# A change to a kernel

A Trainium2 kernel in raw Bass. Each change is traced through the code before it is run; then its result is given, and at the end why.

## The inputs

From the reference program:

~~~python
D_MODEL = 2048
BATCH = 1
SEQ = 256
DEPTH = 2
N_MIXERS = 4
HEAD_DIM = 128
GROUP_WIDTH = D_MODEL // N_MIXERS
MIX_WIDTH = N_MIXERS * GROUP_WIDTH
N_HEADS = GROUP_WIDTH // HEAD_DIM
Q_BLOCK = 128
ROPE_THETA = 10000.0
RMS_EPS = 1e-6
NEG_INF = -1e30
CMP_LEN = 32
CMP_STRIDE = 16
CMP_HIDDEN = HEAD_DIM
SEL_LEN = 64
SEL_TOPN = 16
WINDOW = 512
FORCED_BONUS = 1e6
MLA_Q_RANK = 384
MLA_KV_RANK = 128
MLA_NOPE = 128
MLA_ROPE = 64
MLA_V = 128
IN_WIDTH = sum(width for _, width in IN_SPLITS)
DEPTH_2 = 1
HEAD_DIM_2 = 64
A_HEADS = 8
A_WIDTH = A_HEADS * HEAD_DIM_2
DILATED_PAIRS = ((128, 1), (512, 4), (2048, 16))
B_WIDTH = 512
CONV_WIDTH = 31
C_Q_HEADS = 16
C_KV_HEADS = 2
C_WIDTH = C_Q_HEADS * HEAD_DIM_2
C_WINDOW = 128
MIX_WIDTH_2 = A_WIDTH + B_WIDTH + C_WIDTH
IN_WIDTHS = (A_WIDTH, A_WIDTH, A_WIDTH,
             B_WIDTH, B_WIDTH,
             C_WIDTH, C_KV_HEADS * HEAD_DIM_2, C_KV_HEADS * HEAD_DIM_2)
IN_WIDTH_2 = sum(IN_WIDTHS)
BLOCK = 128
EPS = 1e-6
def setup_inputs(seed=0):
    out = dict(first_inputs(seed))
    for name, value in second_inputs(seed + 1).items():
        if name != "x":
            out[name + "_2"] = value
    return out
def setup_inputs(seed=0):
    import zlib
    import numpy as np
    out = dict(_drawn_inputs(seed))
    spreads = {}
    factors = {'nsa_cmp_pos_k': 22.356,
     'nsa_cmp_pos_v': 6.719,
     'mla_q_norm_g': 8.0,
     'mla_kv_norm_g': 7.518,
     'norm1_g_2': 8.0,
     'a_q_g_2': 8.0,
     'a_k_g_2': 8.0,
     'conv_b_2': 25.149,
     'conv_ln_g_2': 45.393,
     'conv_ln_b_2': 43.131,
     'c_q_g_2': 8.0,
     'c_k_g_2': 8.0,
     'c_sinks_2': 149.316,
     'norm2_g_2': 6.082}
    for name, (base, spread) in spreads.items():
        noise = np.random.default_rng([zlib.crc32(name.encode()), seed]).standard_normal(out[name].shape)
        drawn = base * np.exp(spread * noise) if base else spread * noise
        out[name] = jnp.asarray(drawn.astype(out[name].dtype))
    for name, factor in factors.items():
        out[name] = (out[name] * factor).astype(out[name].dtype)
    return out
~~~

## The kernel

This version passes the check below. Parts that the changes do not touch are left out, as marked.

~~~python
from contextlib import ExitStack
import numpy as np
import concourse.bass as bass
from concourse import mybir
P = 128
F32 = mybir.dt.float32
F32R = mybir.dt.float32r
BF16 = mybir.dt.bfloat16
ALU = mybir.AluOpType
ACT = mybir.ActivationFunctionType
AX = mybir.AxisListType.X
LAYERS = 2
DM = 2048
T = 256
# ... lines 15 to 18 left out
H = 4
HD = 128
# ... lines 21 to 28 left out
GN = 512
# ... lines 30 to 32 left out
PARTS = 8
# ... lines 34 to 54 left out
GROUPS_2 = (
    ("c_q0", ((2560, 512),), "t"),
    ("c_kv", ((3584, 256),), "t"),
    ("b_u", ((1536, 512),), "t"),
    ("b_gate", ((2048, 512),), "t"),
    ("c_q1", ((3072, 512),), "t"),
    ("a_q", ((0, 512),), "t"),
    ("a_k", ((512, 512),), "t"),
# ... lines 63 to 70 stand in the diff
        self.weight, self.pieces, self.kts, self.layout = weight, pieces, kts, layout
        self.pair, self.operand, self.ktiles, self.first, self.last = pair, operand, ktiles, first, last
        self.n = sum(w for _, w in pieces)
        self.after_mid = None
        self.after = None
# ... lines 76 to 88 left out
    units = [Unit("cmp_w1", ((0, 4 * HD),), (2 * j, 2 * j + 1), "cmp", None, "cmp",
                  CMP_STRIDE, j == 0, j == CMP_STRIDE // 2 - 1) for j in range(CMP_STRIDE // 2)]
# ... lines 91 to 94 left out
    units = [output_unit("w_out", g, pair, 7) for g in range(DM // GN) for pair in range(8)]
    units[6].after_mid = NG * 2
# ... lines 97 to 101 left out
    early, both = (4, 5, 6, 7), (4, 5, 6, 7, 0, 1)
# ... lines 103 to 114 left out
LAYER_SLOTS = with_compress_units(slots_of(input_units("w_in", GROUPS))) + output_slots()
# ... lines 116 to 123 left out
def unit_of_2(slot, n):
    return sum(len(s) for s in SLOTS_2[:slot]) + n
# ... lines 126 to 132 left out
    at, off = {}, base
# ... lines 134 to 235 left out
def build(nc, d, out):
    with ExitStack() as ctx:
        at, end = pages(-(-nc.sbuf_base // 64) * 64)
        assert end <= nc.sbuf_usable_end, (end, nc.sbuf_usable_end)
        def sb(name, shape, dt=F32, where=None):
# ... lines 241 to 252 left out
        ident_b = sb("ident_b", [P, P], BF16)
        tri_up = sb("tri_up", [P, P])
        neg_tri = sb("neg_tri", [P, P])
        causal_b = sb("causal_b", [P, P], BF16)
# ... lines 257 to 263 left out
        one, minus_one, eps, minus_half, inv_512 = cols(1), cols(1), cols(1), cols(1), cols(1)
# ... lines 265 to 269 left out
        neg_max, den, factor = cols(8), cols(8), cols(8)
# ... lines 271 to 292 left out
        qrT = sb("qrT", [P, 3, T])
# ... lines 294 to 323 left out
        prob2, probT2 = sb("prob2", [P, 1536]), sb("probT2", [P, 1536])
# ... lines 325 to 330 left out
        mask_c = sb("mask_c", [P, 384], BF16)
        log_count = sb("log_count", [P, 384])
        count_hi, count_lo, ident_r = sb("count_hi", [P, 384], F32R), sb("count_lo", [P, 384], F32R), sb("ident_r", [P, P], F32R)
# ... lines 334 to 340 left out
        psum = ctx.enter_context(nc.psum_tensor("psum", [P, 8, 512], F32))
        acc = [psum[:, 0:2, :], psum[:, 2:4, :]]
        accf = [a.rearrange("p b c -> p (b c)") for a in acc]
        st = psum[:, 4:8, :].rearrange("p b c -> p (b c)")
# ... lines 345 to 354 left out
        def s(name):
            if name not in named:
                named[name] = sem(name)
            return named[name]
        consts_loaded = sem("consts_loaded")
        masks_loaded = sem("masks_loaded")
        x_first, raw_first, first_high, first_low = sem("x_first"), sem("raw_first"), sem("first_high"), sem("first_low")
# ... lines 362 to 393 left out
        operands = {"x": (xh, xl), "mix": (mh, ml), "mix2": (mh2, ml2), "act": (ah, al)}
# ... lines 395 to 425 left out
        def load_unit(sp, place, n, unit, src):
# ... lines 427 to 439 left out
            sp.dma_start(buffer[:, 0:len(unit.kts), 0:w], src(unit, c0, w)).then_inc(loaded, 16)
        def split_high(place, n, unit):
            act = nc.scalar
            buffer, loaded, count = raw_buffer(place, n, unit)
            act.wait_ge(loaded, count)
            act.wait_ge(unit_used, place.units + n + 1)
            k = len(unit.kts)
            act.activation(wh[:, n % SPLIT_SLOTS, 0:k, 0:unit.n], buffer[:, 0:k, 0:unit.n],
                           ACT.Copy).then_inc(hi_done, 1)
# ... lines 449 to 456 left out
        def multiply(place, n, unit, operand=None, pieces=None):
# ... lines 458 to 485 left out
            for kk, kt in enumerate(unit.kts):
# ... lines 487 to 498 left out
                else:
                    for j in range(H):
                        o = accf[unit.pair][:, j * T:(j + 1) * T]
                        f = slice(j * P, (j + 1) * P)
                        pe.matmul(o, hi_w[:, f], ah_[:, kt, :], start=first and j % 2 == 0, stop=False,
                                  skip_group_check=True)
                        pe.matmul(o, lo_w[:, f], ah_[:, kt, :], start=False, stop=False, skip_group_check=True)
                        ins = pe.matmul(o, hi_w[:, f], al_[:, kt, :], start=False, stop=last,
                                        skip_group_check=True)
# ... lines 508 to 529 left out
            mid()
            dve.drain().then_inc(dve_mid_done, 1)
        def nothing():
            pass
        def score_places():
# ... lines 535 to 546 stand in the diff
                nc.tensor.matmul(o, q(h, blk), k(h)[:, 0:n], start=opens, stop=False, skip_group_check=True)
        def pe_scores(q, k):
            pe_full_scores(q, k)
            return pe_causal_masks()
        def pe_transpose_probs(p):
# ... lines 552 to 556 left out
        def pe_values(terms, o, width=HD):
            pe = nc.tensor
            for h in range(4):
                for blk in range(TB):
# ... lines 561 to 565 left out
                    for i, (a, b) in enumerate(prods):
                        ins = pe.matmul(o(h, blk), a, b, start=i == 0, stop=i == len(prods) - 1,
                                        skip_group_check=True)
# ... lines 569 to 571 left out
        def act_softmax(place, name, p):
            act = nc.scalar
            act.wait_ge(s(name + "_max"), place.once)
# ... lines 575 to 585 left out
        def dve_softmax_sum(place, name):
            dve = nc.vector
            dve.wait_ge(s(name + "_exp"), place.once)
# ... lines 589 to 599 left out
        def bc(ap, n):
            return ap.unsqueeze(2).to_broadcast([ap.shape[0], ap.shape[1], n])
        def over(ap, m):
            return ap.unsqueeze(1).to_broadcast([ap.shape[0], m, ap.shape[1]])
# ... lines 604 to 614 left out
        def dve_rope(src, dst, tmp, cos, sin, m, half, parts=P):
# ... lines 616 to 625 left out
        def pool_rstd(count, name, parts, sums=sq_sums, rstd=rstd):
# ... lines 627 to 629 left out
            for part, width in parts:
                pool.tensor_scalar(out=sums[:, part], in0=sums[:, part], scalar1=1.0 / width, scalar2=EPS,
                                   op0=ALU.mult, op1=ALU.add).then_inc(s(name + "_ms"), 1)
# ... lines 633 to 651 left out
        def wait_x(eng, name, updates, b):
            if name == "pre" and updates == 0:
                eng.wait_ge(x_loaded[b], 16)
            else:
                eng.wait_ge(x_ready, BLOCKS * (updates - 1) + b + 1)
        def act_norm(name, scratch, updates, tb):
            act = nc.scalar
            for b in range(BLOCKS if updates <= LAYERS else 1):
                wait_x(act, name, updates, b)
            act.activation(scratch[:, :], x[:, tb, :], ACT.Square, accum_out=x_sums[:, tb:tb + 1])
            act.drain().then_inc(s(name + "_sums"), 1)
# ... lines 663 to 672 left out
        def pe_turn_block(name, updates, b):
            if b == 0:
                if updates:
                    nc.tensor.wait_ge(s("x_half"), updates)
                else:
                    nc.tensor.wait_ge(x_first, 16)
            else:
                wait_x(nc.tensor, name, updates, b)
            for i, ins in enumerate(turn_x(range(4 * b, 4 * b + 4), all_banks, x_column(4 * b))):
                ins.then_inc(s(name + "_turned"), 1)
                if b == 0 and i == 0:
                    yield
                    wait_x(nc.tensor, name, updates, b)
# ... lines 686 to 688 left out
        def x_low(kt, src):
            return nc.vector.scalar_tensor_tensor(out=xl[:, kt, :], in0=src, scalar=norm_g[:, kt:kt + 1],
                                                  in1=xh[:, kt, :].bitcast(F32), op0=ALU.mult, op1=ALU.subtract)
        def act_operand(place, name, part):
            nc.scalar.wait_ge(s(name + "_turned"), PARTS * (place.once - 1) + part + 1)
            for kt in (2 * part, 2 * part + 1):
                ins = x_high(kt, all_banks[:, x_column(kt):x_column(kt) + T])
            ins.then_inc(s(name + "_high"), 1)
        def dve_operand(place, name, part):
            nc.vector.wait_ge(s(name + "_high"), PARTS * (place.once - 1) + part + 1)
            for kt in (2 * part, 2 * part + 1):
# ... lines 700 to 702 left out
        def act_first(place, name, updates, scratch, units):
            nc.scalar.wait_ge(norm_g_loaded, 16 * (updates + 1))
            if updates:
                act_operand(place, name, 0)
                act_operand(place, name, 1)
            else:
# ... lines 709 to 711 left out
                act.wait_ge(s(name + "_turned"), 1)
                x_high(0, all_banks[:, x_column(0):x_column(0) + T])
                x_high(1, all_banks[:, x_column(1):x_column(1) + T]).then_inc(s(name + "_high"), 1)
                act.wait_ge(raw_loaded[0], 16)
                act.activation(wh[:, 0, 1, :], raw[:, 0, 1, :], ACT.Copy).then_inc(hi_done, 1)
# ... lines 717 to 727 stand in the diff
            def operand(n):
                dve_operand(place, name, n)
            def split(n):
                split_low(place, n, units[n])
            if not updates:
# ... lines 733 to 745 left out
                for n in range(2, PARTS):
# ... lines 747 to 767 left out
        def pe_idle_products(n, wide=True):
            for _ in range(n):
# ... lines 770 to 772 left out
                else:
                    nc.tensor.matmul(acc[0][:, 0, 0:P], ident[:, :], ident[:, :], start=True, stop=True,
                                     skip_group_check=True)
        def pe_first_operand(place, name, n, updates):
            if n < PARTS:
# ... lines 778 to 784 left out
                nc.tensor.wait_ge(s(name + "_operand"), PARTS * (place.once - 1) + n + 1)
# ... lines 786 to 815 left out
        def act_mix_high(place, name, hi, kt0, bank):
            nc.scalar.activation(hi[:, kt0:kt0 + 4, :].rearrange("p k t -> p (k t)"),
                                 st[:, bank * 512:bank * 512 + 1024], ACT.Copy).then_inc(s(name + "_mix_high"), 1)
        def dve_mix_low(place, name, hi, lo, kt0, bank):
            nc.vector.wait_ge(s(name + "_mix_high"), place.once)
            nc.vector.tensor_tensor(out=lo[:, kt0:kt0 + 4, :].rearrange("p k t -> p (k t)"),
                                    in0=st[:, bank * 512:bank * 512 + 1024],
# ... lines 823 to 842 left out
        def _(sp):
            def layer_src(l):
                return lambda unit, c0, w: weight_src(unit, l, c0, w)
            sp.dma_start(ident[:, :], d["c_ident"]).then_inc(ident_loaded, 16)
            def load_x(c0, c1, loaded):
                sp.dma_start(x[:, :, c0:c1], d["x"][0].rearrange("(b p) n -> p b n", p=P)[:, :, c0:c1])\
# ... lines 849 to 856 stand in the diff
                place = in_layer(l)
                for n in load_order():
                    if l == 0 and n in (2, 3, 4):
                        load_x((n - 1) * GN, n * GN, x_loaded[n - 1])
# ... lines 861 to 864 left out
                    if l == 0 and n == PARTS - 1:
# ... lines 866 to 872 left out
            with sp.Fori(0, FFN_STEPS) as i:
                place = ffn_place(i)
                for n, unit in enumerate(gate_up_units()):
                    load_unit(sp, place, n, unit, lambda unit, c0, w: rows(unit.weight, 0).rearrange(
                        "(t p) n -> p t n", p=P)[:, unit.kts[0]:unit.kts[-1] + 1, bass.ds(i * GN, GN)])
            with sp.Fori(0, 2) as i:
                place = down_place(i)
                for g in range(2):
                    for j, unit in enumerate(down_units(g)):
                        load_unit(sp, place, g * DOWN_UNITS + j, unit, lambda unit, c0, w: rows(unit.weight, 0).rearrange(
# ... lines 883 to 891 left out
        def _(pool):
# ... lines 893 to 898 left out
            for l in range(LAYERS):
# ... lines 900 to 919 left out
                pool.wait_ge(s("pre_turned"), PARTS * place.once)
# ... lines 921 to 927 left out
                pool.wait_ge(s("pre_operand"), PARTS * place.once)
# ... lines 929 to 936 left out
                pool.wait_ge(s("post_sums"), place.once)
# ... lines 938 to 954 left out
            pool.wait_ge(s("first2_turned"), PARTS)
            load(conv_raw[0:TAPS, :], d["conv_w_2"][0, :, :], block2_loads)
            pool_norm(place, "first2")
            pool.wait_ge(s("first2_operand"), PARTS)
# ... lines 959 to 974 left out
        def _(pe):
# ... lines 976 to 978 left out
            for l in range(LAYERS):
                place = in_layer(l)
                def mla_turn_latents():
# ... lines 982 to 990 left out
                    pe.wait_ge(layer_loads, 16 * LAYER_LOADS * place.once)
# ... lines 992 to 1018 left out
                def nsa_compress_hidden():
                    n_rows = 2 * CMP_ROWS
                    for i in range(2):
                        for half in range(2):
                            part = cmp_sum[0:n_rows, (2 * half + i) * HD:(2 * half + i + 1) * HD]
                            ins = pe.matmul(st[:, 1536 + 16 * i:1536 + 16 * (i + 1)], part,
                                            cmp_pick[0:n_rows, 2 * i + half, :], start=half == 0, stop=half == 1,
                                            skip_group_check=True)
                    return ins
                def fox_sums():
                    o = st[:, 1280:1280 + T]
                    for first, which, table in ((True, 0, tri_up[:, :]), (True, 0, None), (False, 1, tri_up[:, :])):
                        dst = o[:, 0:P] if table is not None and first else o[:, P:T]
                        ins = pe.matmul(dst, fox_col[:, which, :], one.to_broadcast([P, P]) if table is None else table,
                                        start=first, stop=True, skip_group_check=True)
                    return ins
                def nsa_compress_out():
                    pe.wait_ge(w2_loaded, 32 * place.once)
                    pe.matmul(st[0:NCMP, 1536:1536 + HD], hidT[:, 0:NCMP], w2[:, 0, :], start=True, stop=True,
                              skip_group_check=True)
                    return pe.matmul(st[:, 1536 + HD:1536 + 2 * HD], hid_v[:, :, :].rearrange("p h n -> p (h n)"),
                                     w2[:, 1, :], start=True, stop=True, skip_group_check=True)
# ... lines 1041 to 1051 left out
                            ins = pe.transpose(st[:, j * T + tb * P:j * T + (tb + 1) * P], rope_out[:, tb, j, :],
                                               ident[:, :])
                    return ins
                def mla_scores():
                    pe_full_scores(lambda h, blk: qnT[:, h, blk * P:(blk + 1) * P], lambda h: knT[:, h, :])
                    def rope_product(h, blk):
                        half = slice(64 * (h // 2), 64 * (h // 2) + 64)
# ... lines 1059 to 1070 stand in the diff
                    for blk in range(TB):
                        for h in range(H):
                            pe.matmul(place(blk, h), qkT[:, h, blk * P:(blk + 1) * P], kcT[:, :],
                                      start=blk == 0 and h == 0, stop=False, skip_group_check=True)
                    masks = cmp_mask_b[:, :].rearrange("p (b n) -> p b n", b=TB).unsqueeze(2)
                    return pe.matmul(st[:, 1536:1536 + TB * H * NCMP].rearrange("p (b h n) -> p b h n", b=TB, h=H),
                                     ident_b[:, :], masks.to_broadcast([P, TB, H, NCMP]), start=False, stop=True,
                                     skip_group_check=True)
# ... lines 1079 to 1083 left out
                def sb_scores():
                    for h in range(H):
                        pe.matmul(st[:, h * T:(h + 1) * T], sb_kT[:, h, 0:P], sb_qT[:, h, :],
                                  start=h % 2 == 0, stop=True, skip_group_check=True)
                        pe.matmul(st[:, 1024 + h * P:1024 + (h + 1) * P], sb_kT[:, h, P:T], sb_qT[:, h, P:T],
                                  start=h == 0, stop=True, skip_group_check=True)
                def sb_decays():
                    for h in range(H):
                        k0, k1 = st[:, h * T:(h + 1) * T], st[:, 1024 + h * P:1024 + (h + 1) * P]
                        sp1 = prob[:, 1024 + h * P:1024 + (h + 1) * P]
                        for o, lhsT, rhs in ((k0, neg_tri[:, :], prob[:, h * T:(h + 1) * T]),
                                             (k0[:, P:T], minus_one.to_broadcast([P, P]), sp1),
                                             (k1, neg_tri[:, :], sp1)):
                            pe.matmul(o, lhsT, rhs, start=False, stop=True, skip_group_check=True)
                    for h in range(H):
                        for o in (st[:, h * T:h * T + P], st[:, 1024 + h * P:1024 + (h + 1) * P]):
                            ins = pe.matmul(o, ident_b[:, :], strict_t_b[:, :], start=False, stop=True,
                                            skip_group_check=True)
# ... lines 1102 to 1109 left out
                def nsa_values():
                    def o(h, blk):
                        return st[:, h * 512 + blk * HD:h * 512 + (blk + 1) * HD]
                    for blk in range(TB):
                        for h in range(H):
                            rows_ = slice(32 * h, 32 * h + NCMP)
                            pe.matmul(o(h, blk), pcT[rows_, blk, :], v_cmp[rows_, :], start=blk == 0, stop=False,
                                      skip_group_check=True)
# ... lines 1118 to 1126 left out
                def fox_all_scores():
                    for h, blk, o, n, opens in score_places():
                        pe.matmul(o, fox_qT[:, h, blk * P:(blk + 1) * P], fox_kT[:, h, 0:n], start=opens, stop=False,
                                  skip_group_check=True)
# ... lines 1131 to 1172 left out
                                           ident[:, :])
                return ins
            def turn_pairs(src, bank):
                for j in range(4):
                    for tb in range(TB):
                        ins = pe.transpose(st[:, bank * 512 + j * T + tb * P:bank * 512 + j * T + (tb + 1) * P],
                                           src[:, tb, j * P:(j + 1) * P], ident[:, :])
                return ins
            def small_scores(qT, kT, first, mask):
                def place_product(parity, i, blk, start):
                    c = 2 * parity + i
                    half = slice(64 * parity, 64 * parity + 64)
                    c0, n = (c * T, T) if blk else (1024 + c * P, P)
                    j = first + 2 * i + parity
                    pe.matmul(st[:, c0:c0 + n], qT[half, j // 2, blk * P:(blk + 1) * P], kT(j)[half, 0:n],
                              start=start, stop=False, skip_group_check=True)
                for i in range(2):
                    place_product(0, i, 0, i == 0)
# ... lines 1191 to 1211 stand in the diff
                return st[64 * parity:64 * parity + 64, 1536:2048].rearrange("p (i t) -> p i t", i=2)
            def c_scores(group, first):
                return small_scores(cqT, lambda j: ckT[:, group, :], first, c_masks)
            def c_values(group):
                for kb in range(TB):
                    for parity in (0, 1):
                        o, c0 = value_rows(parity), (1024 + 2 * parity * P if kb else 2 * parity * T)
                        n = P if kb else T
                        rhs = probT2[:, c0:c0 + 2 * n].rearrange("p (i t) -> p i t", i=2)
                        ins = pe.matmul(o[:, :, P:T] if kb else o, cv[:, kb, 64 * group:64 * group + 64], rhs,
                                        start=kb == 0, stop=kb == 1, skip_group_check=True)
                return ins
            def a_scores(first):
                return small_scores(aqT, lambda j: akT[:, j // 2, :], first, a_masks)
            def a_values(first):
                for kb in range(TB):
                    for i in range(2):
                        for parity in (0, 1):
                            j, c = first + 2 * i + parity, 2 * parity + i
                            o, c0 = value_rows(parity)[:, i, :], (1024 + c * P if kb else c * T)
                            ins = pe.matmul(o[:, P:T] if kb else o, av[:, kb, 64 * j:64 * j + 64],
                                            probT2[:, c0:c0 + (P if kb else T)], start=kb == 0 and i == 0,
                                            stop=kb == 1, skip_group_check=True)
# ... lines 1235 to 1333 left out
        def _(act):
            act.sem_inc(act_mid_done, 1)
            after_unit, after_signal = {}, {}
            act.wait_ge(ident_loaded, 16)
            act.activation(hid_pos, ident[:, 0:2], ACT.Copy)
            class Splits:
# ... lines 1340 to 1342 left out
                def next(self):
                    n, self.n = self.n, self.n + 1
                    split_high(self.place, n, self.units[n])
                    after_unit.get(n, nothing)()
# ... lines 1347 to 1365 left out
            for l in range(LAYERS):
                place = in_layer(l)
                act_first(place, "pre", l, xn, LAYER_SLOTS[0] + LAYER_SLOTS[1])
                def latent_squares():
                    act.wait_ge(s("latents"), place.once)
# ... lines 1371 to 1376 left out
                def latents_turned():
                    act.wait_ge(layer_loads, 16 * LAYER_LOADS * place.once)
# ... lines 1379 to 1397 left out
                def small_nonlinear():
                    act.wait_ge(s("small_group"), place.once)
# ... lines 1400 to 1406 left out
                def compressed_exp():
                    act.wait_ge(s("cmp_shifted"), place.once)
# ... lines 1409 to 1420 left out
                def biased_features(name, dst, b0):
                    act.wait_ge(s(name + "_scaled"), place.once)
                    for h in range(H):
                        act.activation(dst[:, h, :], dst[:, h, :], ACT.Identity, bias=col_bias[:, b0 + h:b0 + h + 1])
                def act_gate(name):
                    act.wait_ge(s(name + "_gate"), place.once)
# ... lines 1427 to 1435 left out
                def ahead_of_last():
                    next_splits(l)
                    act.wait_ge(s("first_rows"), place.once)
# ... lines 1439 to 1441 left out
                splits = Splits(place, LAYER_SLOTS)
                slots_with_mids(splits, LAYER_SLOTS, {
# ... lines 1444 to 1448 left out
                    8: lambda: (hidden_silu(),
                                scaled(qrT[:, 0:2, :].rearrange("p h t -> p (h t)"), st[:, 0:512], MLA_SCALE)),
# ... lines 1451 to 1471 left out
                for tb in range(TB):
                    act.activation(tmp2[:, tb, 0:n], acc[pair][:, tb, 0:n], ACT.Square, scale=x_rstd[:, tb:tb + 1])
            def head_squares(name, pair, n):
                squares(pair, n)
# ... lines 1476 to 1485 stand in the diff
                    for h in range(4):
                        part = prob2[:, base + h * n:base + (h + 1) * n]
                        act.activation(part, part, ACT.Copy, scale=factor[:, blk * 4 + h:blk * 4 + h + 1])
            def out_high(name, kt0):
                act.activation(mh2[:, kt0:kt0 + 2, :].rearrange("p k t -> p (k t)"), st[:, 1536:2048], ACT.Copy)\
                    .then_inc(s(name + "_out_high"), 1)
# ... lines 1492 to 1494 left out
            def conv_gate_sigmoid():
                for tb in range(TB):
                    ins = act.activation(tmp2[:, tb, :], acc[1][:, tb, :], ACT.Sigmoid, scale=x_rstd[:, tb:tb + 1])
                ins.then_inc(s("b_gate2"), 1)
# ... lines 1499 to 1514 left out
            def final_x_high(kts):
                act.wait_ge(norm_g_loaded, 16 * (LAYERS + 2))
                for kt in kts:
                    ins = x_high(kt, st[:, x_column(kt) - 2048:x_column(kt) - 2048 + T])
                ins.then_inc(s("second3_high"), 1)
            def last_x_high():
                for part in range(2):
                    act.wait_ge(s("second3_turned"), part + 1)
                    for k in (2 * part, 2 * part + 1):
                        kt = EARLY_KT + k
                        ins = x_high(kt, st[:, x_column(kt) - 2048:x_column(kt) - 2048 + T])
                    ins.then_inc(s("second3_high"), 1)
# ... lines 1527 to 1533 stand in the diff
                0: lambda: (act.activation(ident_r[:, :], ident[:, :], ACT.Copy), act.wait_ge(block2_loads, 16 * BLOCK2_LOADS),
                            act.activation(count_hi[:, :], log_count[:, :], ACT.Copy).then_inc(s("count_hi2"), 1)),
                1: lambda: (head_squares("cq02", 0, 512),
                            act.activation(flat(conv_wT[:, :, :]), st[:, 1536:1536 + 4 * TAPS], ACT.Copy)),
# ... lines 1538 to 1557 stand in the diff
            ffn_split(3)
            def act_turned(i):
                act.activation(flat(ah[:, :, :])[:, bass.ds((i - 1) * 1024, 1024)], st[:, 0:1024], ACT.Copy)\
                    .then_inc(ffn_high, 1)
            def gate_part():
# ... lines 1563 to 1565 left out
            def ffn_step(i, first):
                pl = ffn_place(i)
                for n, unit in enumerate(units):
                    if not (first and n < SLOT_UNITS):
                        split_high(pl, n, unit)
                    if n == SLOT_UNITS and first:
                        last_x_high()
                    elif n == SLOT_UNITS + 1 and first:
                        for tb in range(TB):
                            act_norm("second3", xn3, LAYERS + 1, tb)
                    elif n == 3 and not first:
                        act_mid(pl, -1, 0, nothing)
                    elif n == 7:
                        act_mid(pl, 0, FFN_SLOT_ENDS[0], nothing if first else lambda: act_turned(i))
                    elif n == 11:
# ... lines 1581 to 1584 left out
            for i in range(2):
                pl = down_place(i)
                for n, unit in enumerate(down_units(0) + down_units(1)):
                    split_high(pl, n, unit)
# ... lines 1589 to 1598 left out
        def _(dve):
            def tt(out_, in0, in1, op):
                return dve.tensor_tensor(out=out_, in0=in0, in1=in1, op=op)
# ... lines 1602 to 1605 left out
            after_unit, after_signal = {}, {}
# ... lines 1607 to 1612 left out
            def update_x(layers):
                def update(b):
                    if layers:
                        dve.wait_ge(s("post_rstd"), layers)
                        parts = 1 if b else 2
                        for part in range(parts):
# ... lines 1619 to 1624 left out
                            ins.then_inc(x_ready if part == parts - 1 else s("x_half"), 1)
# ... lines 1626 to 1634 left out
            class Splits:
# ... lines 1636 to 1638 left out
                def next(self):
                    n, self.n = self.n, self.n + 1
                    split_low(self.place, n, self.units[n])
                    after_unit.get(n, nothing)()
# ... lines 1643 to 1662 left out
            for l in range(LAYERS):
# ... lines 1664 to 1670 left out
                def biased(g, parts):
                    dve.wait_ge(bias_loaded, 16 * ((place.once - 1) * BIAS_TOTAL + bias_after[g]))
# ... lines 1673 to 1676 left out
                def latents():
# ... lines 1678 to 1683 left out
                    dve.wait_ge(s("pre_rstd"), TB * place.once)
# ... lines 1685 to 1687 left out
                    dve.wait_ge(s("mla_rstd"), place.once)
# ... lines 1689 to 1701 left out
                def compressed_blocks():
                    dve.tensor_copy(rope_in_m[:, :, 0:4, :].rearrange("p b h c -> p b (h c)"),
                                    st[:, 1024:1536].rearrange("p (b n) -> p b n", b=TB))
                    dve.wait_ge(s("cmp_high"), place.once)
# ... lines 1706 to 1720 left out
                def small_group():
# ... lines 1722 to 1736 left out
                    dve.wait_ge(s("small_nonlinear"), place.once)
# ... lines 1738 to 1777 left out
                def compressed_softmax():
# ... lines 1779 to 1785 left out
                    dve.wait_ge(s("cmp_exp"), place.once)
# ... lines 1787 to 1793 left out
                def sb_softplus():
                    dve.wait_ge(s("sb_softplus"), place.once)
# ... lines 1796 to 1801 left out
                def gate_probs(which):
# ... lines 1803 to 1805 left out
                    p1 = prob[:, 0:1024].rearrange("p (h k) -> p h k", h=H)
                    p0 = prob[:, 1024:1536].rearrange("p (h k) -> p h k", h=H)
                    tt(p1, p1, bc(factor[:, 4:8], T), ALU.mult)
                    tt(p0, p0, bc(factor[:, 0:4], P), ALU.mult)
                def gate(name, g):
# ... lines 1811 to 1813 left out
                    dve.wait_ge(s(name + "_gate_silu"), place.once)
# ... lines 1815 to 1817 left out
                def output_group(g):
                    dve.wait_ge(s("y_squares"), 4 * (place.once - 1) + g + 1)
                    dve.wait_ge(post_g_loaded, 16 * place.once)
# ... lines 1821 to 1827 left out
                def close_layer():
                    dve.wait_ge(s("y_squares"), 4 * place.once)
# ... lines 1830 to 1832 left out
                splits = Splits(place, LAYER_SLOTS)
# ... lines 1834 to 1869 left out
            def head_scale(name, pair, n, dst):
                m = TB * n // 64
                dve.wait_ge(s(name + "_rstd"), 1)
                for tb in range(TB):
                    part = rstd[:, tb * m // 2:(tb + 1) * m // 2]
# ... lines 1875 to 1879 left out
            def row_scaled(dst, src):
                for tb in range(TB):
                    dve.tensor_scalar(out=dst[:, tb, :], in0=src[:, tb, :], scalar1=x_rstd[:, tb:tb + 1], scalar2=None,
                                      op0=ALU.mult)
            def first_queries():
                dve.wait_ge(block2_loads, 16 * BLOCK2_LOADS)
                dve.wait_ge(s("first2_rstd"), TB)
                dve.tensor_scalar(out=neg_sinks, in0=sinks, scalar1=-1.0, scalar2=None, op0=ALU.mult)
                dve.wait_ge(s("count_hi2"), 1)
                tt(count_lo[:, :], log_count[:, :], count_hi[:, :].bitcast(F32), ALU.subtract)
                for g in (gq_c, gq_a):
                    dve.tensor_scalar(out=g, in0=g, scalar1=SCALE2, scalar2=None, op0=ALU.mult)
# ... lines 1892 to 1902 left out
            def sinks_max(name, first):
                dve.tensor_reduce(out=neg_max[:, 4:8], in_=scores_1, axis=AX, op=ALU.max, negate=True)
                dve.tensor_reduce(out=neg_max[:, 0:4], in_=scores_0, axis=AX, op=ALU.max, negate=True)
                dve.drain()
                for tb in range(TB):
                    m = neg_max[:, 4 * tb:4 * tb + 4].rearrange("p (q i) -> p q i", q=2)
                    tt(m, m, by_place(neg_sinks[:, first:first + 4]), ALU.min)
                dve.drain()
                for tb in range(TB):
                    m = neg_max[:, 4 * tb:4 * tb + 4].rearrange("p (q i) -> p q i", q=2)
# ... lines 1913 to 1924 stand in the diff
                splits.next()
            def out_low(name, kt0):
                dve.wait_ge(s(name + "_out_high"), 1)
                tt(ml2[:, kt0:kt0 + 2, :].rearrange("p k t -> p (k t)"), st[:, 1536:2048],
                   mh2[:, kt0:kt0 + 2, :].rearrange("p k t -> p (k t)").bitcast(F32), ALU.subtract)
# ... lines 1930 to 1934 left out
            def conv_gate():
                dve.wait_ge(s("b_gate2"), 1)
                tt(u[:, :, :], u[:, :, :], tmp2[:, :, :], ALU.mult)
                dve.drain()
            def conv_centre():
                tt(conv_y[:, :, :], conv_y[:, :, :], over(st[:, 1536:1536 + T], 4), ALU.subtract)
                dve.drain().then_inc(s("conv_centred2"), 1)
            def conv_mean_square():
                dve.tensor_scalar(out=conv_ms[:, 0, :], in0=st[:, 1536:1536 + TB], scalar1=1.0 / 512, scalar2=EPS,
                                  op0=ALU.mult, op1=ALU.add).then_inc(s("conv_ms2"), 1)
            def conv_factors():
                dve.wait_ge(s("conv_rstd2"), 1)
                for tb in range(TB):
                    dve.tensor_scalar(out=conv_stat[:, tb, :], in0=ident[:, :], scalar1=conv_ms[:, 1, tb:tb + 1],
                                      scalar2=None, op0=ALU.mult)
            def conv_normalise():
                tt(conv_y[:, :, :], conv_y[:, :, :], over(st[:, 1536:1536 + T], 4), ALU.mult)
                dve.drain().then_inc(s("conv_normal2"), 1)
            def conv_low():
                dve.wait_ge(s("conv_high2"), 1)
                tt(ml2[:, 4:8, :], conv_sq[:, :, :], mh2[:, 4:8, :].bitcast(F32), ALU.subtract)\
# ... lines 1956 to 1958 left out
            def softmax_sum(name):
                dve.wait_ge(s(name + "_exp"), 1)
                factors(name)
            def add_output(*groups):
                for g in groups:
                    cols_ = slice(g * GN, (g + 1) * GN)
                    tt(x[:, :, cols_], acc[g % 2], x[:, :, cols_], ALU.add)
            def last_output():
                tt(x[:, :, 3 * GN:], acc[1], x[:, :, 3 * GN:], ALU.add).then_inc(x_ready, 1)
# ... lines 1968 to 1973 left out
            def ffn_split(n):
                split_low(ffn_place(0), n, units[n])
            after_signal.clear()
            after_unit.update({n: lambda m=m: dve_taps(m) for n, m in taps_at_unit.items()})
            after_signal.update({h: lambda m=m: dve_taps(m) for h, m in TAPS_AT_MID.items()})
            after_unit[unit_of_2(26, 1)] = conv_low
            after_unit[unit_of_2(31, 0)] = lambda: (final_x_low(range(4, 8), 2), ffn_split(0))
            after_signal[28] = lambda: final_x_low(range(0, 4), 1)
            def mid_taps(h):
                dve_taps(TAPS_IN_MID[h])
            splits = Splits(place, SLOTS_2)
            slots_with_mids(splits, SLOTS_2, {
# ... lines 1986 to 1998 stand in the diff
                18: lambda: add_output(0),
                19: lambda: (softmax_max("a4"), out_low("a0", 0), add_output(1), mid_taps(19), softmax_sum("a4")),
                21: lambda: out_low("a4", 2), 22: conv_centre,
                23: lambda: (conv_mean_square(), add_output(2), conv_factors()),
                24: lambda: (conv_normalise(), add_output(3)), 27: lambda: add_output(0),
                28: lambda: add_output(1), 29: lambda: add_output(2), 31: last_output,
            }, ahead=lambda: ffn_split(1))
            final_x_low(range(8, EARLY_KT), 3).then_inc(s("second3_early"), 1)
            ffn_split(2)
            ffn_split(3)
            def last_x_low():
                for part in range(2):
                    dve.wait_ge(s("second3_high"), 4 + part)
                    for k in (2 * part, 2 * part + 1):
# ... lines 2013 to 2015 left out
            def act_low(i):
                dve.wait_ge(ffn_high, i)
                part = bass.ds((i - 1) * 1024, 1024)
                tt(flat(al[:, :, :])[:, part], st[:, 0:1024], flat(ah[:, :, :])[:, part].bitcast(F32), ALU.subtract)
            def up_part():
                dve.wait_ge(s("second3_rstd"), TB)
                for tb in range(TB):
                    dve.scalar_tensor_tensor(out=act_a[:, tb, :], in0=acc[1][:, tb, :], scalar=x_rstd[:, tb:tb + 1],
                                             in1=silu[:, tb, :], op0=ALU.mult, op1=ALU.mult)
# ... lines 2025 to 2040 left out
            def down_out(i, g):
                part = slice((2 * i + g) * GN, (2 * i + g + 1) * GN)
# ... lines 2043 to 2123 left out
~~~

## The check

Each version is built for the chip and then run in the instruction-level simulator with its race detector on. The run must end, and the outputs must be finite and agree with the reference within bounds. A version can fail by a data race, a semaphore race, a deadlock, NaN or inf, wrong values, a read of memory that it has not written, or a refusal by the build. The simulator fills memory that was never written with NaN and refuses most reads of bytes that still belong to an earlier tile. The race detector takes semaphore waits and drains, with what follows from them, as order. Queue order serves between TensorE's matmuls and transposes, except in the row-tile case below; on another engine it does not order a compute instruction's write after an earlier compute instruction's read, whatever the distance. It also counts as data races, when nothing orders them, two engines on one PSUM bank and 32-partition quadrant, reads included; two matmuls from different row tiles of one tiling mode into one bank and quadrant; and two Pool instructions in which different Q7 cores both read or both write the same 16 partitions, the cores being counted from each operand's start partition. A wait on an engine's compute instruction covers its earlier compute instructions. Most reads of SBUF or PSUM bytes last written under another tensor's name are refused, padding included.

## Change 1, to the kernel above

~~~diff
--- before.py
+++ after.py
@@ -63,8 +63,8 @@
     ("a_v", ((1024, 512),), "t"),
 )
 NSA_KT, SB_KT, FOX_KT, MLA_KT = 4, 0, 8, 12
-TAPS_AT_SLOT = {11: (1,), 12: (1, 1, 1), 14: (1, 1, 1, 1), 16: (1,), 22: (0, 0, 2)}
-TAPS_AT_MID = {10: 1, 12: 1, 14: 3, 15: 1, 16: 1, 17: 3, 18: 1, 19: 4}
+TAPS_AT_SLOT = {11: (1,), 12: (1, 1, 1), 14: (1, 1, 1, 1), 16: (1,), 22: (0, 0, 4)}
+TAPS_AT_MID = {10: 1, 12: 1, 14: 3, 15: 1, 16: 1, 17: 3, 18: 1, 19: 2}
 TAPS_IN_MID = {11: 1, 13: 1, 17: 2, 19: 1}
 class Unit:
     def __init__(self, weight, pieces, kts, layout, pair, operand, ktiles, first, last):
@@ -535,12 +535,14 @@
             for h in range(4):
                 yield h, 1, st[:, h * 256:(h + 1) * 256], 256, h % 2 == 0
                 yield h, 0, st[:, 1024 + h * P:1024 + (h + 1) * P], P, h == 0
+        def pe_causal_mask(bank):
+            o = st[:, bank * 512:(bank + 1) * 512].rearrange("p (h k) -> p h k", h=4 if bank == 2 else 2)
+            o = o if bank == 2 else o[:, :, P:T]
+            return nc.tensor.matmul(o, ident_b[:, :], over(causal_b[:, :], o.shape[1]), start=False, stop=True,
+                                    skip_group_check=True)
         def pe_causal_masks():
-            for o in (st[:, 0:512].rearrange("p (h k) -> p h k", h=2)[:, :, P:T],
-                      st[:, 512:1024].rearrange("p (h k) -> p h k", h=2)[:, :, P:T],
-                      st[:, 1024:1536].rearrange("p (h k) -> p h k", h=4)):
-                ins = nc.tensor.matmul(o, ident_b[:, :], over(causal_b[:, :], o.shape[1]), start=False, stop=True,
-                                       skip_group_check=True)
+            for bank in range(3):
+                ins = pe_causal_mask(bank)
             return ins
         def pe_full_scores(q, k):
             for h, blk, o, n, opens in score_places():
@@ -717,11 +719,21 @@
                 split_high(place, 1, units[1])
                 act_operand(place, name, 1)
             for n in range(2, PARTS):
+                if updates:
+                    if n == 6:
+                        act_operand(place, name, 6)
+                        act_norm(name, scratch, updates, 0)
+                        split_high(place, 7, units[7])
+                    elif n == 7:
+                        act_operand(place, name, 7)
+                        act_norm(name, scratch, updates, 1)
+                    else:
+                        split_high(place, n + 1, units[n + 1])
+                        act_operand(place, name, n)
+                    continue
                 if n >= 6:
                     act_norm(name, scratch, updates, n - 6)
-                ahead = n + 1 if updates else n
-                if ahead < PARTS:
-                    split_high(place, ahead, units[ahead])
+                split_high(place, n, units[n])
                 act_operand(place, name, n)
         def dve_first(place, name, updates, units, update, last_group):
             nc.vector.wait_ge(norm_g_loaded, 16 * (updates + 1))
@@ -849,8 +861,8 @@
                     .then_inc(loaded, 16)
             def load_first():
                 src = weight_src(LAYER_SLOTS[0][0], 0, *LAYER_SLOTS[0][0].pieces[0])
+                load_x(0, 2 * P, x_first)
                 sp.dma_start(raw[:, 0, 0:1, :], src[:, 0:1, :]).then_inc(raw_first, 16)
-                load_x(0, 2 * P, x_first)
                 sp.dma_start(raw[:, 0, 1:2, :], src[:, 1:2, :]).then_inc(raw_loaded[0], 16)
                 load_x(2 * P, GN, x_loaded[0])
             for l in range(LAYERS):
@@ -1059,12 +1071,13 @@
                         o = st[:, h * T:(h + 1) * T] if blk else st[:, 1024 + h * P:1024 + (h + 1) * P]
                         pe.matmul(o, qrT[half, h % 2, blk * P:(blk + 1) * P], qrT[half, 2, 0:T if blk else P],
                                   start=False, stop=False, skip_group_check=True)
-                    for h, blk in ((0, 0), (2, 1), (1, 0)):
+                    for h, blk in ((0, 0), (2, 1), (1, 0), (3, 1)):
                         rope_product(h, blk)
-                    pe.drain()
-                    for h, blk in ((0, 1), (3, 1), (1, 1), (2, 0), (3, 0)):
+                    pe_causal_mask(1)
+                    for h, blk in ((2, 0), (0, 1), (3, 0), (1, 1)):
                         rope_product(h, blk)
-                    return pe_causal_masks()
+                    pe_causal_mask(0)
+                    return pe_causal_mask(2)
                 def compressed_scores():
                     def place(blk, h):
                         return st[:, 1536 + (blk * H + h) * NCMP:1536 + (blk * H + h + 1) * NCMP]
@@ -1191,21 +1204,25 @@
                 for i in range(2):
                     for parity in (0, 1):
                         place_product(parity, i, 1, i == 0)
-                pe.drain()
+                mask((0, 1))
                 for i in range(2):
                     place_product(1, i, 0, False)
-                return mask()
-            def c_masks():
-                for h in range(4):
-                    for c0, n, table in ((h * T, T, mask_c[:, 0:T]), (1024 + h * P, P, mask_c[:, T:T + P])):
-                        ins = pe.matmul(st[:, c0:c0 + n], ident_b[:, :], table, start=False, stop=True,
-                                        skip_group_check=True)
+                return mask((2,))
+            def places(bank):
+                return st[:, bank * 512:(bank + 1) * 512].rearrange("p (m c) -> p m c", m=4 if bank == 2 else 2)
+            def c_masks(banks):
+                for bank in banks:
+                    table = mask_c[:, T:T + P] if bank == 2 else mask_c[:, 0:T]
+                    o = places(bank)
+                    ins = pe.matmul(o, ident_b[:, :], over(table, o.shape[1]), start=False, stop=True,
+                                    skip_group_check=True)
                 return ins
-            def a_masks():
-                for part in (count_hi, count_lo):
-                    for bank, m, table in ((0, 2, part[:, 0:T]), (1, 2, part[:, 0:T]), (2, 4, part[:, T:T + P])):
-                        o = st[:, bank * 512:(bank + 1) * 512].rearrange("p (m c) -> p m c", m=m)
-                        ins = pe.matmul(o, ident_r[:, :], over(table, m), start=False, stop=True,
+            def a_masks(banks):
+                for bank in banks:
+                    o = places(bank)
+                    for part in (count_hi, count_lo):
+                        table = part[:, T:T + P] if bank == 2 else part[:, 0:T]
+                        ins = pe.matmul(o, ident_r[:, :], over(table, o.shape[1]), start=False, stop=True,
                                         skip_group_check=True)
                 return ins
             def value_rows(parity):
@@ -1476,10 +1493,12 @@
                 act.drain().then_inc(s(name + "_squares"), 1)
             def turned_scaled(dst, gain):
                 act.activation(dst, st[:, 0:dst.free_size()], ACT.Copy, scale=gain)
-            def softmax(name, sink=False):
+            def softmax(name, sink=False, divide=True):
                 act_softmax(place, name, prob2)
                 if sink:
                     act.activation(sink_e, sink_e, ACT.Exp).then_inc(s(name + "_sink"), 1)
+                if not divide:
+                    return
                 splits.next()
                 act.wait_ge(s(name + "_factor"), 1)
                 for blk, base, n in ((0, 1024, P), (1, 0, T)):
@@ -1527,7 +1546,7 @@
             units = gate_up_units()
             def ffn_split(n):
                 split_high(ffn_place(0), n, units[n])
-            after_unit[unit_of_2(31, 0)] = lambda: ffn_split(0)
+            after_signal[29] = lambda: ffn_split(0)
             after_unit[unit_of_2(26, 1)] = lambda: (conv_silu(), act.drain(), conv_high())
             splits = Splits(place, SLOTS_2)
             slots_with_mids(splits, SLOTS_2, {
@@ -1538,20 +1557,20 @@
                 3: lambda: (head_squares("ck2", 1, 128), turned_scaled(flat(cqT[:, :, :]), gq_c)),
                 4: lambda: turned_scaled(flat(ckT[:, :, :]), gk_c),
                 5: lambda: softmax("c00", True), 6: lambda: act_copy_half(probT2),
-                7: lambda: (out_high("c00", 8), conv_gate_sigmoid(), softmax("c04", True)),
+                7: lambda: (out_high("c00", 8), conv_gate_sigmoid(), softmax("c04", True, False)),
                 8: lambda: act_copy_half(probT2),
                 9: lambda: (head_squares("cq12", 0, 512), out_high("c04", 10), conv_input()),
                 10: lambda: turned_scaled(flat(cqT[:, :, :]), gq_c),
                 11: lambda: (head_squares("aq2", 1, 512), softmax("c10", True)),
                 12: lambda: act_copy_all(probT2),
-                13: lambda: (head_squares("ak2", 0, 512), out_high("c10", 12), softmax("c14", True)),
+                13: lambda: (head_squares("ak2", 0, 512), out_high("c10", 12), softmax("c14", True, False)),
                 14: lambda: act_copy_all(probT2),
                 15: lambda: (out_high("c14", 14), turned_scaled(flat(aqT[:, :, :]), gq_a), a_values_scaled()),
                 16: lambda: turned_scaled(flat(akT[:, :, :]), gk_a),
                 17: lambda: softmax("a0"), 18: lambda: act_copy_all(probT2),
                 19: lambda: (out_high("a0", 0), softmax("a4")), 20: lambda: act_copy_all(probT2),
                 21: lambda: out_high("a4", 2), 22: conv_square,
-                28: lambda: final_x_high(range(0, 4)), 29: lambda: final_x_high(range(4, 8)),
+                28: lambda: final_x_high(range(0, 4)), 29: lambda: (splits.next(), final_x_high(range(4, 8))),
                 30: lambda: final_x_high(range(8, EARLY_KT)),
             }, ahead=lambda: ffn_split(1))
             ffn_split(2)
@@ -1913,12 +1932,20 @@
                     tt(sink_e[:, 4 * tb:4 * tb + 4].rearrange("p (q i) -> p q i", q=2), m,
                        by_place(sinks[:, first:first + 4]), ALU.add)
                 dve.drain().then_inc(s(name + "_max"), 1)
-            def sinks_sum(name):
+            def sinks_sum(name, divide=False):
                 dve.wait_ge(s(name + "_exp"), 1)
                 dve.wait_ge(s(name + "_sink"), 1)
                 tt(den, den, sink_e, ALU.add)
                 dve.drain()
-                factors(name)
+                if not divide:
+                    factors(name)
+                    return
+                dve.reciprocal(factor, den)
+                dve.drain()
+                p1 = prob2[:, 0:1024].rearrange("p (h k) -> p h k", h=4)
+                p0 = prob2[:, 1024:1536].rearrange("p (h k) -> p h k", h=4)
+                tt(p1, p1, bc(factor[:, 4:8], T), ALU.mult)
+                tt(p0, p0, bc(factor[:, 0:4], P), ALU.mult)
             def factors(name):
                 dve.reciprocal(factor, den)
                 dve.drain().then_inc(s(name + "_factor"), 1)
@@ -1986,13 +2013,13 @@
                 1: first_queries, 2: lambda: head_scale("cq02", 0, 512, split_heads(cqn)), 3: kv_group,
                 5: lambda: (sinks_max("c00", 0), row_scaled(u, acc[0]), sinks_sum("c00")),
                 6: lambda: dve_copy_half(probT2),
-                7: lambda: (sinks_max("c04", 4), out_low("c00", 8), conv_gate(), sinks_sum("c04")),
+                7: lambda: (sinks_max("c04", 4), out_low("c00", 8), conv_gate(), sinks_sum("c04", True)),
                 8: lambda: dve_copy_half(probT2),
                 9: lambda: (head_sums("cq12", 512), out_low("c04", 10), head_scale("cq12", 0, 512, split_heads(cqn))),
                 11: lambda: (sinks_max("c10", 8), head_sums("aq2", 512), mid_taps(11), sinks_sum("c10")),
                 12: lambda: head_scale("aq2", 1, 512, split_heads(aqn)),
                 13: lambda: (sinks_max("c14", 12), head_sums("ak2", 512), out_low("c10", 12), mid_taps(13),
-                             sinks_sum("c14")),
+                             sinks_sum("c14", True)),
                 14: lambda: head_scale("ak2", 0, 512, split_heads(akn)),
                 15: lambda: out_low("c14", 14),
                 17: lambda: (softmax_max("a0"), mid_taps(17), softmax_sum("a0")),
~~~

### Trace

1. The hunks, in order.
 - Tap tables: slot 22 goes from (0,0,2) to (0,0,4), mid 19 from 4 to 2.
 - `pe_causal_mask(bank)` is split out of `pe_causal_masks`; banks 4, 5, 6 of PSUM (`st` banks 0 to 2).
 - `act_first`, with updates: the order of `act_operand`, `act_norm` and `split_high` for n = 6, 7.
 - `load_first`: `load_x(0, 2 * P, x_first)` moves before the `raw_first` DMA.
 - `mla_scores`: rope products reordered, `pe.drain()` replaced by `pe_causal_mask(1)`.
 - `small_scores`: its drain replaced by `mask((0, 1))`; `c_masks` and `a_masks` take banks.
 - ACT `softmax(..., divide=False)` for c04 and c14; `ffn_split(0)` moves to `after_signal[29]`; `splits.next()` is added in mid 29.
 - DVE `sinks_sum(name, True)` for c04 and c14 scales `prob2` itself.

2. Taps. Before: slots 1+3+4+1+2 = 11, mids 1+1+3+1+1+3+1+4 = 15, in-mid 1+1+2+1 = 5, total 31. After: 13+13+5 = 31 = `CONV_WIDTH`. The last taps stay at the third unit of slot 22, where two taps already ran, ahead of `conv_centre` in mid 22. Count and finishing place are kept.

3. Causal masks. Bank 0 or 1 viewed as [P,2,256] and cut to `P:T` gives [P,2,128]; bank 2 gives [P,4,128]. These are the same three destinations as before, and `causal_b` is widened by `over` to the same m. The operands are bf16 on both sides, as before.

4. `act_first` with updates. n=2..5 gives split 3..6 and operand 2..5. n=6 gives operand 6, norm 0, split 7. n=7 gives operand 7, norm 1. Earlier it was norm 0, split 7, operand 6, norm 1, operand 7. The splits keep the order 3..7, so `hi_done` counts the same units; `_high` still climbs by part.
 Can operand 6 now wait on something behind it? It waits `_turned` >= 7 (plus 8 per earlier use), and `pe_turn_block` waits only `x_half` or `x_ready` in the printed lines, not the norms or split 7. Norm 0 still precedes split 7. `act_norm` drains before it signals, so the two writes of `scratch` stay ordered. The path without updates keeps `split_high(place, n, ...)` for n = 2..7, all below PARTS. No cycle appears.

5. `load_first`. The two transfers write `x` and `raw`, with separate semaphores `x_first` and `raw_first`. `src` is defined above both. Each waiter waits for its own 16, so issue order does not matter.

6. `mla_scores` row tiles. `half = slice(64 * (h // 2), ...)`: h 0,1 use row tile 0; h 2,3 use row tile 64. Destination for blk 1 is bank h//2; for blk 0 it is bank 2.
 - First group: (0,0) tile 0 bank 2; (2,1) tile 64 bank 1; (1,0) tile 0 bank 2; (3,1) tile 64 bank 1. No bank meets both tiles.
 - `pe_causal_mask(1)`: contraction over 128 rows, bank 1.
 - Second group: (2,0) tile 64 bank 2; (0,1) tile 0 bank 0; (3,0) tile 64 bank 2; (1,1) tile 0 bank 0. No clash inside the group.
 Bank 2 meets tile 0 in the first group and tile 64 in the second. Does anything order (1,0) before (2,0)? The stated check takes queue order between TensorE instructions except across row tiles of one mode. The mask uses all 128 rows, so it is in another mode from both neighbours: (1,0) precedes the mask and the mask precedes (2,0), each by queue order. The Trainium skill's tensor engine page adds that matmuls start and finish in program order. The chain closes, unless a detector compares the two tiles without such a chain, which stays a small risk.

7. Values in `mla_scores`. All eight pairs occur once: (0,0),(2,1),(1,0),(3,1),(2,0),(0,1),(3,0),(1,1). The opening flags are all in `pe_full_scores`, so every later product accumulates. Mask 1 comes after both bank 1 products; masks 0 and 2 come last. Sums are unchanged apart from rounding.

8. `small_scores`. First group: parity 0 blk 0, tile 0, bank 2, columns 1024..1279. Then blk 1: c = 0,1 tile 0 bank 0; c = 2,3 tile 64 bank 1. `mask((0, 1))` issues full-row matmuls into banks 0 and 1. Last: parity 1 blk 0, tile 64, bank 2, columns 1280..1535, `start=False`. The tile change in bank 2 again has full-row matmuls between. As the skill's PSUM page says of `first_mm`, the opening product at i = 0 cleared bank 2's bits, so c = 2,3 columns are clear and get overwritten; their mask comes afterwards. Banks 0 and 1 are complete before their masks.

9. Mask shapes. `places(bank)` is [P,2,256] or [P,4,128], 512 fp32, one bank. `mask_c[:, 0:T]` and `mask_c[:, T:T + P]` match. `a_masks` adds count_hi then count_lo per bank, with float32r operands on both sides as before. The old functions held no wait, so none was lost.

10. ACT `divide=False`. It returns before `splits.next()` and the `_factor` wait. DVE's `sinks_sum(..., True)` returns before `factors`, which held both the `_factor` increment and its `splits.next()`. Both engines therefore drop the same early unit, and no one waits for c04_factor or c14_factor. Mids 7 and 13 now take no early unit, so the slot loop must catch up by itself; its body is left out.

11. DVE scaling. `den` is added after the `_exp` and `_sink` waits, then a drain, `reciprocal(factor, den)`, a drain, then two in-place products. `prob2[:, 0:1024]` as [P,4,256] takes `factor[:, 4:8]`; 1024:1536 as [P,4,128] takes `factor[:, 0:4]`. This matches ACT's `factor[:, blk * 4 + h]`. ACT's exponentials precede the waited signals.
 Who reads next? PE transposes `prob2` after mid 7 or 13. The mid ends with `dve.drain().then_inc(dve_mid_done, 1)`, which follows the products. PE's wait on it is in left-out lines, though mids 7 and 13 also have DVE read `st` in `sinks_max` and `out_low`. The later rewrite of `factor` in mid 11 follows that drain. ACT's next rewrite of `prob2` follows `c10_max`, later on DVE.

12. Mid 29 on ACT. Before: mid 29, unit (31,0), then `ffn_split(0)`. Now: the next unit inside the mid, `final_x_high(range(4, 8))`, the signal, then `ffn_split(0)`. If that next unit is (31,0), `wh` slots and `hi_done` keep their order, matching DVE's `after_unit[unit_of_2(31, 0)]`. Could the earlier split wait for PE, which waits for mid 29? The slot sizes and `SPLIT_SLOTS` are left out; the printed lines show no cycle. DVE's `final_x_low(range(4, 8), 2)` needs the second `second3_high`, which ACT still gives without needing DVE's low part.

13. Weighing. The counts, places and sums all hold. The riskiest new access is the tile 64 write into bank 2 after tile 0 with no drain, closed by the full-row `pe_causal_mask(1)` and `mask((0, 1))` between them. The smaller risk is the unit order around mid 29. The forecast is a pass; a race over bank 2 would be the likeliest failure.

Verdict before the run: it passes the check (chance of passing: 77 in 100).

### Result

The version failed with a data race.

~~~text
PsumBankConflict: PSUM bank conflict (core 0): PE WRITE(psum) and the earlier PE WRITE(psum) both use PSUM bank 6, partitions 0-31, and nothing orders them: the earlier instruction is PE instruction #828 and engine PE is only synchronized with PE instructions through #721. PSUM collision: two Tensor Engine matmuls from different row tiles (stationary operands at SBUF partitions 0 and 64, tiling mode 64x128) write the same PSUM bank quadrant (partitions 0-127 and 0-127) without ordering. The PE array runs different row tiles of one tiling mode concurrently; on trn2 this is NRT error 1004 (PSUM_COLLISION) at 4 or more fp32 columns per matmul and silently wrong sums at 1-2 columns.
Prior Instruction I-3115 :  PE Matmult out=[dt.float32@psum_set+3200:[[4096, 128], [1, 128]]] in=[dt.float32@qrT_78_set+512:[[768, 64], [1, 128]], dt.float32@qrT_78_set+256:[[768, 64], [1, 128]]] start_tensor_calc=False stop_tensor_calc=False tile_size=(64, 128) tile_position=(0, 0) 
Current Instruction I-3118 :  PE Matmult out=[dt.float32@psum_set+3328:[[4096, 128], [1, 128]]] in=[dt.float32@qrT_78_set+49664:[[768, 64], [1, 128]], dt.float32@qrT_78_set+49152:[[768, 64], [1, 128]]] start_tensor_calc=False stop_tensor_calc=False tile_size=(64, 128) tile_position=(64, 0) 
~~~

## Trying a fix

Step 6 found the place but closed it wrongly. Bank 6 starts at 3072, so I-3115 at 3200 is `rope_product(1, 0)` from partition 0, and I-3118 at 3328 is `rope_product(2, 0)` from partition 64. I-3116 is (3, 1), and I-3117 is `pe_causal_mask(1)`. Queue order does not serve between these two row tiles, and the full-row mask between them supplies no wait: the message has PE synchronized only through #721, while the earlier write is #828. The line that set it off is the one that puts `pe_causal_mask(1)` in place of `pe.drain()`. `small_scores` has the same slip: `mask((0, 1))` replaced the drain between parity 0 and parity 1 products in bank 6. A repair needs a drain before the second group in both places; the reordered products and early masks can stay.

~~~diff
--- before.py
+++ after.py
@@ -1075,4 +1075,5 @@
                         rope_product(h, blk)
                     pe_causal_mask(1)
+                    pe.drain()
                     for h, blk in ((2, 0), (0, 1), (3, 0), (1, 1)):
                         rope_product(h, blk)
@@ -1206,4 +1207,5 @@
                         place_product(parity, i, 1, i == 0)
                 mask((0, 1))
+                pe.drain()
                 for i in range(2):
                     place_product(1, i, 0, False)
~~~

Each drain follows every tile 0 write into bank 6 and precedes every tile 64 write there, so both pairs are ordered. Inside each group a bank meets one row tile only, and the masks use all rows. The drains add no semaphore count and no space, and they wait only on earlier PE work. What remains is a fault that the first one hid, most likely in the reordered splits around slot 31 or in the `divide=False` path, whose slot loops are left out. Chance of passing: 80 in 100.

The patched version passed the check.

The run confirms that the two drains remove the conflict at I-3118 and leave no other failure that the check sees; the patched version was not run on a chip. The patch cures the fault. Each drain also waits for the bank 4 or 5 products and masks before it, more than the bank 6 pair needs, and it gives up the replacement of drains by masks. The drain in `small_scores` was not tested alone.

## Why change 1 failed

The deciding rule is the check's: queue order serves between TensorE's matmuls and transposes, except between two matmuls from different row tiles of one tiling mode into one bank and quadrant, and waits and drains give the order there. Before the change, `pe.drain()` protected the pair in both `mla_scores` and `small_scores`.

Row tiles of one mode colliding in one bank and quadrant is real on a chip (1004 or wrong sums). The runs here were in the simulator, so they do not show whether a full-row matmul in between keeps them apart on a chip.

The trace in hindsight. Step 6 went wrong. It found the exact pair, (1,0) before (2,0) in bank 2 of `st`, then closed it: "(1,0) precedes the mask and the mask precedes (2,0), each by queue order." It assumed without checking that two queue-order links through a full-row matmul add up to order between row tiles. The page's sentence that matmuls start and finish in program order was too weak a support, since the PSUM page of the Trainium skill reports collisions between row tiles all the same.

Step 8 repeated the error for `small_scores` with "full-row matmuls between", and step 13 called the place closed. Step 6 did voice the doubt about a detector without such a chain, and step 13 named bank 2 as the likeliest failure, but step 6 weighed it as small and step 13 still forecast a pass. The recounts of taps (31) in step 2 and of the eight rope pairs in step 7 hold, and the patched version keeps the mid 29 order that step 13 named as the smaller risk.

To carry over. When a drain between matmuls from different row tiles of one tiling mode into one PSUM bank and quadrant is removed, look for another drain or a semaphore wait that orders them; under this check a full-row matmul in the queue between them is not one.
